# A change to a kernel

A Trainium2 kernel in raw Bass. Each change is traced through the code before it is run; then its result is given, and at the end why.

## The inputs

From the reference program:

~~~python
D_MODEL = 1024
BATCH = 1
SEQ = 256
DEPTH = 1
DEC_BATCH = 8
DEC_SEQ = 4
PAST_LEN = 256
PAGE_SIZE = 128
HEAD_DIM = 64
DSA_GROUPS = ((128, 1), (512, 4), (2048, 16))
DSA_HEADS = 4
DSA_BLOCK = 128
MOBA_HEADS = 4
MOBA_BLOCK = 256
MOBA_TOPK = 3
MOBA_Q_CHUNK = 64
ROT_DIM = HEAD_DIM // 4
ROPE_THETA = 500000.0
D_FF = -(-8 * D_MODEL // (3 * 256)) * 256
N_DSA_GROUPS = len(DSA_GROUPS)
DSA_WIDTH = N_DSA_GROUPS * DSA_HEADS * HEAD_DIM
DSA_OUT = DSA_HEADS * HEAD_DIM
MOBA_WIDTH = MOBA_HEADS * HEAD_DIM
W_IN_SPLITS = [DSA_WIDTH, 2 * DSA_WIDTH, 3 * DSA_WIDTH, 3 * DSA_WIDTH + MOBA_WIDTH,
               3 * DSA_WIDTH + 2 * MOBA_WIDTH, 3 * DSA_WIDTH + 3 * MOBA_WIDTH,
               3 * DSA_WIDTH + 3 * MOBA_WIDTH + D_MODEL]
W_IN_COLS = 3 * DSA_WIDTH + 3 * MOBA_WIDTH + 2 * D_MODEL
LN_EPS = 1e-5
ALPHA = (2 * DEPTH) ** 0.25
BETA = (8 * DEPTH) ** -0.25
kernel_name = "dilated_moba_gated_deepnorm_decoder_step"
_drawn_inputs = setup_inputs
def setup_inputs(seed: int = 0) -> dict:
    key = jax.random.key(seed)
    ks = jax.random.split(key, 24)
    f32 = jnp.float32
    nrm = lambda k, shape, s: jax.random.normal(k, shape, f32) * s
    n_pages = PAST_LEN // PAGE_SIZE
    n_used = DEC_BATCH * n_pages
    n_phys = n_used + max(1, n_used // 4)
    page_table = jax.random.permutation(ks[0], n_phys)[:n_used].reshape(DEC_BATCH, n_pages).astype(jnp.int32)
    lw = [min(w, PAST_LEN) for w, _ in DSA_GROUPS]
    return {
        'x_prompt': nrm(ks[1], (BATCH, SEQ, D_MODEL), 1.0),
        'x_sample': nrm(ks[2], (DEC_BATCH, DEC_SEQ, D_MODEL), 1.0),
        'cache_kv_a0': nrm(ks[3], (DEPTH, DEC_BATCH, lw[0], 2, DSA_HEADS, HEAD_DIM), 1.0),
        'cache_kv_a1': nrm(ks[4], (DEPTH, DEC_BATCH, lw[1], 2, DSA_HEADS, HEAD_DIM), 1.0),
        'cache_kv_a2': nrm(ks[5], (DEPTH, DEC_BATCH, lw[2], 2, DSA_HEADS, HEAD_DIM), 1.0),
        'cache_kv_b': nrm(ks[6], (DEPTH, n_phys, PAGE_SIZE, 2, MOBA_HEADS, HEAD_DIM), 1.0),
        'page_table': page_table,
        'c_prompt': nrm(ks[7], (BATCH, D_MODEL), 1.0),
        'c_sample': nrm(ks[8], (DEC_BATCH, D_MODEL), 1.0),
        'w_ada': nrm(ks[9], (DEPTH, D_MODEL, 6 * D_MODEL), 0.5 * D_MODEL ** -0.5),
        'b_ada': nrm(ks[10], (DEPTH, 6 * D_MODEL), 0.02),
        'w_in': nrm(ks[11], (DEPTH, D_MODEL, W_IN_COLS), D_MODEL ** -0.5),
        'w_pa': nrm(ks[12], (DEPTH, DSA_OUT, D_MODEL), DSA_OUT ** -0.5),
        'w_pb': nrm(ks[13], (DEPTH, MOBA_WIDTH, D_MODEL), MOBA_WIDTH ** -0.5),
        'w_o': nrm(ks[14], (DEPTH, D_MODEL, D_MODEL), BETA * D_MODEL ** -0.5),
        'ln1_g': 1.0 + nrm(ks[15], (DEPTH, D_MODEL), 0.02),
        'ln1_b': nrm(ks[16], (DEPTH, D_MODEL), 0.02),
        'w_up': nrm(ks[17], (DEPTH, D_MODEL, 2 * D_FF), D_MODEL ** -0.5),
        'w_down': nrm(ks[18], (DEPTH, D_FF, D_MODEL), BETA * D_FF ** -0.5),
        'ln2_g': 1.0 + nrm(ks[19], (DEPTH, D_MODEL), 0.02),
        'ln2_b': nrm(ks[20], (DEPTH, D_MODEL), 0.02),
    }
def setup_inputs(seed=0):
    import zlib
    import numpy as np
    out = dict(_drawn_inputs(seed))
    spreads = {}
    factors = {'cache_kv_b': 6.395, 'ln1_g': 7.707, 'ln1_b': 7.771, 'ln2_g': 8.014, 'ln2_b': 8.339}
    for name, (base, spread) in spreads.items():
        noise = np.random.default_rng([zlib.crc32(name.encode()), seed]).standard_normal(out[name].shape)
        drawn = base * np.exp(spread * noise) if base else spread * noise
        out[name] = __import__('jax').numpy.asarray(drawn.astype(out[name].dtype))
    for name, factor in factors.items():
        out[name] = (out[name] * factor).astype(out[name].dtype)
    return out
~~~

## The kernel

This version passes the check below. Parts that the changes do not touch are left out, as marked.

~~~python
import math
from contextlib import ExitStack
import concourse.bass as bass
from concourse import mybir
from concourse.alu_op_type import AluOpType as ALU
F32 = mybir.dt.float32
F32R = mybir.dt.float32r
ACT = mybir.ActivationFunctionType
D = 1024
KT = D // 128
PROMPT = 256
DEC_B, DEC_T = 8, 4
SAMPLE = DEC_B * DEC_T
# ... lines 14 to 17 left out
E = 64
# ... lines 19 to 24 left out
BUF = tuple(min(w, PAST) for w in WIN)
ALPHA = 2.0 ** 0.25
EPS = 1e-5
SCALE = E ** -0.5
NEG = -1.0e30
RAW = 3
# ... lines 31 to 65 left out
def sample_mask():
    import numpy as np
    b, _, t = row_of(np.arange(128))
# ... lines 69 to 76 left out
    own = new_b[None, :] == b[:, None]
# ... lines 78 to 93 left out
C_END = C_SEL + SAMPLE
# ... lines 95 to 140 left out
N_ADA_BEFORE = [sum(ada_chunk(m) is not None for m in range(n)) for n in range(DOWN0 + 13)]
# ... lines 142 to 144 left out
class Count:
    def __init__(self, sem):
        self.sem, self.n = sem, 0
    def up(self, ins):
        ins.then_inc(self.sem, 1)
        self.n = self.n + 1
# ... lines 151 to 161 left out
    return sum(len(heads) for _, _, heads in UNITS[:u])
def keys_of(u):
    br, t, _ = UNITS[u]
# ... lines 165 to 167 left out
def build(nc, x_prompt, x_sample, cache_a, cache_rows, cache_b, page_table, c_prompt, c_sample, w_ada, b_ada, w_in,
          w_pa, w_pb, w_o, ln1_g, ln1_b, w_up, w_down, ln2_g, ln2_b, const,
          y_prompt, y_sample, kv_prompt, kv_sample):
# ... lines 171 to 173 left out
    def sb(name, shape, dt=F32, offset=None):
        size = 4
        for n in shape[1:]:
            size *= n
        if offset is None:
            offset = at[0]
            at[0] += (size + 31) // 32 * 32
        return nc.alloc_sbuf_tensor_at(name, list(shape), dt, offset=offset), offset
    xT, _ = sb("xT", [128, KT, TOK])
    act_hi, _ = sb("act_hi", [128, KT, TOK], F32R)
    act_lo, _ = sb("act_lo", [128, KT, TOK], F32R)
    raw, _ = sb("raw", [128, RAW, 2048])
    w_hi, _ = sb("w_hi", [128, SPLIT, 1024], F32R)
    w_lo, _ = sb("w_lo", [128, SPLIT, 1024], F32R)
    cst, _ = sb("cst", [128, C_END])
    qkvg, o_qkvg = sb("qkvg", [128, 32, TOK])
    kvin, _ = sb("kvin", [128, 2, 6, 256])
    kT, o_kT = sb("kT", [128, 1664])
    qz, o_qz = sb("qz", [128, 4, 2, 4, 48])
    tok, o_tok = sb("tok", [128, 3, 2, 1024])
    tmp, o_tmp = sb("tmp", [128, 3840])
    o_tokens, o_otok = sb("o_tokens", [128, 2, 2, 256])
    q_rows, _ = sb("q_rows", [128, 4, 2, 128], F32, o_otok)
    mod, _ = sb("mod", [128, 48, 9])
    rowbuf, _ = sb("rowbuf", [128, 3, 256])
# ... lines 199 to 205 stand in the diff
    s_prb, _ = sb("s_prb", [128, 832], F32, o_tmp + 832 * 4)
    s_prbT, _ = sb("s_prbT", [128, 10, 128], F32, o_qz)
    kc_a, _ = sb("kc_a", [128, 2, 704], F32, o_kT)
    kc_b, _ = sb("kc_b", [128, 2, 704], F32, o_tmp)
    newk, _ = sb("newk", [128, 2, 4, SAMPLE], F32, o_kT + 2 * 704 * 4)
    assert 2 * 704 + 2 * 4 * SAMPLE <= 1664
    msk, _ = sb("msk", [128, 768], F32, o_tmp)
    prb, _ = sb("prb", [128, 2, 768], F32, o_tmp + 768 * 4)
    prbT, _ = sb("prbT", [128, 2, 768], F32, o_tmp + 3 * 768 * 4)
    oT_hi, _ = sb("oT_hi", [128, 4, TOK], F32R, o_kT)
    oT_lo, _ = sb("oT_lo", [128, 4, TOK], F32R, o_qz)
    assert 4 * TOK <= 2 * 832 and 4 * TOK <= 4 * 2 * 4 * 48
# ... lines 218 to 224 stand in the diff
    rstd, _ = sb("rstd", [128, TOK], F32, o_tmp + 4 * TOK * 4)
    h_t, _ = sb("h_t", [128, 2, TOK], F32, o_tmp + 5 * TOK * 4)
    k_early, _ = sb("k_early", [128, 6, 256], F32, o_qkvg + 24 * TOK * 4)
    k_late, _ = sb("k_late", [128, 6, 256], F32, o_tmp + 3 * 768 * 4)
    v_more, _ = sb("v_more", [128, 6, 256], F32, o_kT)
    o_masked, _ = sb("o_masked", [128, 2, 512], F32, o_qkvg + 8 * TOK * 4)
    gated, _ = sb("gated", [128, 4, TOK], F32, o_tmp)
    shift, _ = sb("shift", [128, TOK], F32, o_tmp)
    off_mean, _ = sb("off_mean", [128, TOK], F32, o_tmp + TOK * 4)
    off_sq, _ = sb("off_sq", [128, TOK], F32, o_tmp + 2 * TOK * 4)
# ... lines 235 to 241 stand in the diff
    assert at[0] <= nc.sbuf_usable_end
    psum = nc.alloc_psum_tensor("psum", [128, 8, 512], F32)
    def sem(name):
        return nc.alloc_semaphore(name)
    const_in, x_in, c_in, rows_in, pages_in = sem("const_in"), sem("x_in"), sem("c_in"), sem("rows_in"), sem("pages_in")
    ln_rows_in = sem("ln_rows_in")
# ... lines 248 to 250 left out
    stored_k, stored_v, y_stored = sem("stored_k"), sem("stored_v"), sem("y_stored")
    hi_ready, lo_ready, half_used = sem("hi_ready"), sem("lo_ready"), sem("half_used")
    acc_free = [sem("acc_free0"), sem("acc_free1")]
    turned_c, turned_rows, turned_x = sem("turned_c"), sem("turned_rows"), sem("turned_x")
# ... lines 255 to 276 left out
    centred = sem("centred")
    centred_s, h2s_ready, pool_step, x1_scaled = (sem(n) for n in ("centred_s", "h2s_ready", "pool_step", "x1_scaled"))
    x1_ready, h2_ready, h2_hi, h2_lo = (sem(n) for n in ("x1_ready", "h2_ready", "h2_hi", "h2_lo"))
# ... lines 280 to 287 stand in the diff
        extra = sum(1 for m in (PAB0, PAB0 + 1) if m % RAW == slot and n >= m)
        return 16 * (n // RAW + 1 + extra)
    UP_PAIRS = 3
# ... lines 291 to 307 left out
        place, _ = kv_place(b, kind)
# ... lines 309 to 322 left out
    def split_hi(act, nb, slot4, rslot, hh, need, by_rows=False):
# ... lines 324 to 329 left out
        nc.scalar.activation(part(w_hi, slot4, by_rows), raw_half(rslot, hh, by_rows), ACT.Copy).then_inc(hi_ready, 1)
    def split_lo(dve, nb, slot4, rslot, hh, by_rows=False):
        dve.wait_ge(hi_ready, nb + 1)
        nc.vector.tensor_tensor(part(w_lo, slot4, by_rows), raw_half(rslot, hh, by_rows),
                                part(w_hi, slot4, by_rows).bitcast(F32), ALU.subtract).then_inc(lo_ready, 1)
# ... lines 335 to 352 left out
    PAB_BANK = (0, 1, 6, 3)
    SHIFT_BLOCKS = 2
# ... lines 355 to 360 stand in the diff
    def _(sp):
        sp.dma_start(cst[:, 0:C_COS], const[:, 0:C_COS]).then_inc(const_in, 16)
# ... lines 363 to 370 left out
        def load(n, slot, src, dst):
            free_slot(n)
            sp.dma_start(dst, src).then_inc(raw_in[slot], 16)
# ... lines 374 to 376 left out
        for n in range(MIX0):
            load_ada(n)
            if n == 0:
# ... lines 380 to 385 stand in the diff
        def load_kv(b, kind):
            s = kv_in[kv_place(b, kind)[0]]
            sp.dma_start(kv_tiles(b, kind, 0)[:, 0, :], cache_a[0][b, :, kind, :]).then_inc(s, 16)
            sp.dma_start(kv_tiles(b, kind, 1, 2), cache_a[1][b, :, kind, :].rearrange("(n p) c -> p n c", p=128)).then_inc(s, 16)
            src = cache_a[2][b, :, kind, :].rearrange("(g r) c -> g r c", r=16)[:, 0:4, :]
            sp.dma_start(kv_tiles(b, kind, 5)[0:64, 0, :], src).then_inc(s, 16)
# ... lines 392 to 395 left out
        def load_static(n):
# ... lines 397 to 401 left out
            elif n < WO0:
                j = n - PAB0
                dst = raw[:, n % RAW, :].rearrange("p (k n) -> p k n", k=4)
                load(n, n % RAW, w_pa_v[:, :, 512 * j:512 * j + 512], dst[:, 0:2, :])
                sp.dma_start(dst[:, 2:4, :], w_pb_v[:, :, 512 * j:512 * j + 512]).then_inc(raw_in[n % RAW], 16)
# ... lines 407 to 413 left out
        for n in range(MIX0, GATE0):
            c = (n - MIX0) // 2
            if n == MIX0:
# ... lines 417 to 419 left out
                sp.dma_start(cst[:, C_COS:C_MS], const[:, C_COS:C_MS]).then_inc(tables_in, 16)
# ... lines 421 to 425 left out
            if n == MIX0 + 9:
                sp.dma_start(cst[:, C_MS:C_END], const[:, C_MS:C_END]).then_inc(masks_in, 16)
# ... lines 428 to 455 left out
        with sp.Fori(1, UP_TRIPS) as i:
            for k in range(6):
# ... lines 458 to 460 left out
                sp.sem_inc(sp_past, 1)
# ... lines 462 to 464 left out
        for n in range(DOWN0, DOWN0 + 12):
            c, hcol = (n - DOWN0) % 6, (n - DOWN0) // 6
# ... lines 467 to 482 stand in the diff
    def mm3(out, hi_l, lo_l, hi_r, lo_r, start, stop):
        nc.tensor.matmul(out, hi_l, hi_r, start=start, stop=False, skip_group_check=True)
        nc.tensor.matmul(out, hi_l, lo_r, start=False, stop=False, skip_group_check=True)
        return nc.tensor.matmul(out, lo_l, hi_r, start=False, stop=stop, skip_group_check=True)
    def unit_mm(pe, nb, slot, bank, rhs_ready=None, before=0):
        pe.wait_ge(lo_ready, nb + 1)
        wh, wl = part(w_hi, slot, False), part(w_lo, slot, False)
        for k in range(KT):
            if rhs_ready is not None:
                pe.wait_ge(rhs_ready, before + k + 1)
            mm = mm3(psum[:, bank, 0:TOK], wh[:, k, :], wl[:, k, :], act_hi[:, k, :], act_lo[:, k, :], k == 0, k == KT - 1)
# ... lines 494 to 496 left out
    def ada_mm(pe, n):
        i, slot, bank = N_ADA_BEFORE[n], n % RAW, ada_bank(N_ADA_BEFORE[n])
# ... lines 499 to 501 left out
        for k in range(KT):
            q = 32 * (k % 4)
            mm = nc.tensor.matmul(psum[q:q + 32, bank, 0:256], c_z[:, k, :], raw8(slot)[:, k, :], start=(k < 4), stop=(k >= 4),
                                  skip_group_check=True)
        mm.then_inc(ada_used, 1)
    def ada_turn(pe, i):
        pe.wait_ge(ada_row, i + 1)
        for hh in range(2):
            mm = nc.tensor.matmul(psum[:, ada_bank(i), 256 + 9 * hh:256 + 9 * hh + 9], rowbuf[:, i % 3, 128 * hh:128 * hh + 128],
                                  cst[:, C_ADA:C_ADA + 9], start=True, stop=True, skip_group_check=True)
# ... lines 512 to 515 left out
    def _(pe):
        pe.wait_ge(const_in, 16)
        pe.wait_ge(c_in, 32)
# ... lines 519 to 526 stand in the diff
                for k in range(KT):
                    mm = nc.tensor.transpose(psum[:, 1 + 2 * t + k // 4, 128 * (k % 4):128 * (k % 4) + 128],
                                             x_tok[:, t, 128 * k:128 * k + 128], ident)
                    if k % 4 == 3:
                        mm.then_inc(turned_x, 1)
            for k in range(KT):
                mm = nc.tensor.transpose(psum[:, 0, SAMPLE * k:SAMPLE * k + SAMPLE],
                                         x_tok[0:SAMPLE, 2, 128 * k:128 * k + 128], cst[0:SAMPLE, 0:SAMPLE])
# ... lines 535 to 553 left out
        for j in range(8):
# ... lines 555 to 558 left out
            for kind in range(2):
                bank = 2 * (1 - j % 2) + kind
# ... lines 561 to 571 left out
                nc.tensor.transpose(psum[0:SAMPLE, bank, 256:384], qkvg[:, blk, PROMPT:TOK], ident).then_inc(tok_turned, 1)
# ... lines 573 to 575 left out
        def keys_turn(i):
            half, hp, q = i // 8, i // 4 % 2, i % 4
# ... lines 578 to 584 left out
            for n, (tile, nr, _) in enumerate(kv_pieces()):
                bank = 4 + 2 * (q % 2) + (n >= 3)
# ... lines 587 to 590 left out
        def sample_scores(quad):
            half, hp = quad // 2, quad % 2
# ... lines 593 to 596 left out
            for g, (c0, n, bank, o0) in enumerate(KEY_COLS):
                for q in range(4):
                    mm = nc.tensor.matmul(psum[32 * q:32 * q + 32, bank, o0:o0 + n], qz[:, g, hp, q, 16 * half:16 * half + 32],
                                          keys_at(q)[:, c0:c0 + n], start=(quad == 0 and g in (0, 2)), stop=(quad == 3),
                                          skip_group_check=True)
            mm.then_inc(scored_s, 1)
        def new_scores():
            pe.wait_ge(new_keys, 24)
            for g, (bank, o0) in enumerate(NEW_AT):
                for hp in range(2):
                    nc.tensor.matmul(psum[:, bank, o0:o0 + SAMPLE], q_rows[:, g, hp, :], newk[:, hp, g, :], start=False, stop=(hp == 1),
                                     skip_group_check=True)
# ... lines 609 to 629 left out
        def sample_values(half):
            if half == 1:
                pe.wait_ge(masked_s, 1)
            for g in range(4):
                nc.tensor.matmul(psum[:, 7, 256 * (g // 3):256 * (g // 3) + 256], s_prbT[0:SAMPLE, 6 + g, :],
                                 tok[0:SAMPLE, 2, 1, 256 * g:256 * g + 256], start=(g == 0), stop=False,
                                 skip_group_check=True)
# ... lines 637 to 645 left out
        def prompt_scores(u):
# ... lines 647 to 650 left out
            for i, h in enumerate(heads):
                p0, c0 = E * (h % 2), 512 * i
                for g in ((0, 1, 2) if br == 0 else (3,)):
                    mm = nc.tensor.matmul(psum[:, 2 + c0 // 512, c0 % 512:c0 % 512 + nk],
                                          qkvg[p0:p0 + E, q_blk(g, h // 2), 128 * t:128 * t + 128],
                                          qkvg[p0:p0 + E, k_blk(g, h // 2), 0:nk], start=True, stop=True,
                                          skip_group_check=True)
# ... lines 658 to 670 left out
        def prompt_values(u):
# ... lines 672 to 677 left out
            for i, h in enumerate(heads):
                for g in groups:
                    for kb in range(t + 1):
                        mm = nc.tensor.matmul(psum[:, 6, E * i:E * i + E], prbT[:, u % 2, 128 * n:128 * n + 128],
                                              tok[:, kb, 1, 256 * g + E * h:256 * g + E * h + E],
                                              start=(g == groups[0] and kb == 0), stop=(g == groups[-1] and kb == t),
                                              skip_group_check=True)
# ... lines 685 to 712 left out
        for f in range(4):
            for half in range(2):
                mm = nc.tensor.matmul(psum[:, 7, SAMPLE * f:SAMPLE * f + SAMPLE], o_masked[:, half, 128 * f:128 * f + 128],
                                      cst[:, C_SEL:C_SEL + SAMPLE], start=(f == 0 and half == 0), stop=(half == 1),
                                      skip_group_check=True)
# ... lines 718 to 753 left out
        for m in range(KT):
            pe.wait_ge(*((gated_ready, 13 + m) if m < 2 else (z_ready, m - 1)))
            unit_mm(pe, H_WO + m, (H_WO + m) % SPLIT, m % 2, merged_lo if m == 0 else None)
            if m == SHIFT_BLOCKS:
                for k in range(SHIFT_BLOCKS):
                    pe.wait_ge(z_ready, k + 1)
                    mm = ones_mm(2, xT, k, k == 0, k == SHIFT_BLOCKS - 1)
# ... lines 761 to 769 left out
        def up_pair(j, first=False):
            for q in range(4):
                nb = j * 4 + (H_UP + q)
                if q < 2 and first:
                    pe.wait_ge(z_ready, KT)
# ... lines 775 to 784 left out
        with pe.Fori(1, UP_TRIPS) as i:
            for k in range(UP_PAIRS):
                up_pair(i * 3 + k)
# ... lines 788 to 801 stand in the diff
            for k in range(2):
                c = 512 * k + 128 * m
                mm = mm3(psum[:, 4 * hcol + m, 0:TOK], wh[:, c:c + 128], wl[:, c:c + 128],
# ... lines 805 to 824 left out
        for m in range(4):
            for kk in range(FT - 6, FT, 2):
# ... lines 827 to 833 stand in the diff
        act.wait_ge(c_zero, 1)
        nc.scalar.activation(c_z[:, :, 0:9], psum[:, 0, 0:72].rearrange("p (k c) -> p k c", c=9), ACT.Silu).then_inc(c_ready, 1)
        def ada_rows(i):
            act.wait_ge(ada_used, i + 1)
            nc.scalar.activation(rowbuf[:, i % 3, :], psum[:, ada_bank(i), 0:256], ACT.Copy).then_inc(ada_row, 1)
        def h_leading(k):
            act.wait_ge(h_ready, k + 1)
            nc.scalar.activation(act_hi[:, k, :], qkvg[:, k, :], ACT.Copy).then_inc(h_hi, 1)
        for i in range(N_ADA0):
            ada_rows(i)
            if i == 4:
                for j in range(2):
                    act.wait_ge(turned_x, j + 1)
                    nc.scalar.activation(xT[:, 4 * j:4 * j + 4, 0:128], psum[:, 1 + j, :].rearrange("p (k c) -> p k c", c=128),
                                         ACT.Copy).then_inc(x_ready_act, 1)
# ... lines 849 to 856 left out
        for c in range(MIX_N):
            for hh in range(2):
# ... lines 859 to 861 left out
                if c in ROPED:
                    act.wait_ge(half_used, nb + 1)
                    nc.scalar.activation(qkvg[:, 2 * c + hh, :], psum[:, hh, 0:TOK], ACT.Copy).then_inc(evicted, 1)
# ... lines 865 to 868 left out
        for j in range(8):
            act.wait_ge(tok_turned, 2 * j + 1)
            bank = 2 * (1 - j % 2)
            nc.scalar.activation(tok[:, 0:2, 1, 128 * j:128 * j + 128],
                                 psum[:, bank, 0:256].rearrange("p (t c) -> p t c", t=2), ACT.Copy)
            nc.scalar.activation(tok[0:SAMPLE, 2, 1, 128 * j:128 * j + 128], psum[0:SAMPLE, bank, 256:384],
                                 ACT.Copy).then_inc(v_tok, 1)
        for i in range(16):
# ... lines 877 to 879 left out
            nc.scalar.activation(keys_at(i % 4)[:, 0:384], psum[:, 4 + 2 * (i % 2), 0:384], ACT.Copy).then_inc(kt_x, 1)
            if i in (5, 7):
                hi_static(act, H_GATE + i // 2)
        for br, (c0, c1) in enumerate(((0, 544), (544, 832))):
            act.wait_ge(max_s, br + 1)
            nc.scalar.activation(s_prb[:, c0:c1], s_msk[:, c0:c1], ACT.Exp, bias=small[:, 4 + br:5 + br], scale=SCALE,
                                 accum_out=small[:, 6 + br:7 + br]).then_inc(exp_s, 1)
        def softmax_exp(u):
# ... lines 888 to 891 left out
            for i in range(len(UNITS[u][2])):
                r, n = rows_before(u) + i, keys_of(u)
                act.wait_ge(maxed, r + 1)
                nc.scalar.activation(prb[:, u % 2, i * n:i * n + n], msk[:, i * n:i * n + n], ACT.Exp,
                                     bias=small[:, 16 + r:17 + r], scale=SCALE, accum_out=small[:, 32 + r:33 + r]).then_inc(exped, 1)
# ... lines 897 to 904 left out
        for s in range(16):
# ... lines 906 to 913 left out
            if s == 2:
                for n0, n1, rows_n, turned_n in ((0, 3, 128, 1), (3, 4, 64, 1), (4, 6, 128, 2), (6, 8, SAMPLE, 2), (8, 10, SAMPLE, 3)):
                    act.wait_ge(probT_turned, turned_n)
                    c0 = 128 * (n0 % 4)
                    src = psum[0:rows_n, 4 + n0 // 4, c0:c0 + 128 * (n1 - n0)].rearrange("p (k c) -> p k c", c=128)
# ... lines 919 to 977 left out
        nc.scalar.activation(off_mean[:], psum[:, 3, 0:TOK], ACT.Copy).then_inc(off_ready, 1)
        nc.scalar.activation(off_sq[:], psum[:, 3, 0:TOK], ACT.Square).then_inc(off_ready, 1)
        act.wait_ge(var_ready, 1)
        nc.scalar.activation(rstd[:], off_sq[:], ACT.Sqrt, bias=cst[:, C_EPS:C_EPS + 1]).then_inc(std_ready, 1)
# ... lines 982 to 984 left out
        for m in range(KT):
            act.wait_ge(h2_ready, m + 1)
            nc.scalar.activation(act_hi[:, m, 0:PROMPT], h2_t[:, m, 0:PROMPT], ACT.Identity,
                                 bias=mod[:, 24 + m, 0:1]).then_inc(h2_hi, 1)
            if m == 2:
                act.wait_ge(h2s_ready, 1)
                nc.scalar.activation(act_hi[:, :, PROMPT:TOK], h2_t[:, :, PROMPT:TOK], ACT.Copy).then_inc(h2_hi, 1)
        hi_static(act, H_UP + 2)
        hi_static(act, H_UP + 3)
        def up_pair(j, k, i):
            for q in range(4):
# ... lines 996 to 1006 left out
                if q >= 2:
                    fi = j * 2 + (q - 2)
                    act.wait_ge(f_ready, fi + 1)
                    nc.scalar.activation(block_at(f_hi, fi), f_t[:, q - 2, :], ACT.Copy).then_inc(f_hi_ready, 1)
        for j in range(3):
            up_pair(j, j, 0)
            if j == 1:
                act.wait_ge(x1_scaled, 1)
                for m in range(KT):
                    nc.scalar.activation(xT[:, m, :], xT[:, m, :], ACT.Identity, bias=lnp[:, 72 + m:73 + m],
                                         scale=lnp[:, 64 + m:65 + m]).then_inc(x1_ready, 1)
# ... lines 1018 to 1020 left out
        for j in range(UP_PAIRS * UP_TRIPS, PAIRS):
            up_pair(j, 0, 0)
# ... lines 1023 to 1042 stand in the diff
        def link(ins):
# ... lines 1044 to 1049 stand in the diff
        for c in (8, 32):
            link(V.tensor_scalar_add(lnp[:, c:c + 8], lnp[:, c:c + 8], 1.0))
        def ada_add(i):
            a = ADA_FIRST[i] if i < N_ADA0 else i
            dve.wait_ge(ada_turned, i + 1)
            V.tensor_tensor(mod[:, 2 * a:2 * a + 2, :], psum[:, ada_bank(i), 256:274].rearrange("p (h c) -> p h c", h=2),
                            lnp[:, 2 * a:2 * a + 2].unsqueeze(2).broadcast_to([128, 2, 9]), ALU.add).then_inc(ada_mod, 1)
        def modulate_samples(dst, src, k, sh, sc):
            by_b = lambda i: mod[:, 8 * i + k:8 * i + k + 2, 1:9].unsqueeze(3).broadcast_to([128, 2, DEC_B, DEC_T])
            d4 = dst[:, k:k + 2, PROMPT:TOK].rearrange("p k (b t) -> p k b t", t=DEC_T)
            s4 = src[:, k:k + 2, PROMPT:TOK].rearrange("p k (b t) -> p k b t", t=DEC_T)
            link(V.tensor_tensor(d4, s4, by_b(sc), ALU.mult))
            link(V.tensor_tensor(d4, d4, by_b(sh), ALU.add))
        def modulate_prompt(dst, src, m, sh, sc, done):
            V.tensor_scalar(dst[:, m, 0:PROMPT], src[:, m, 0:PROMPT], mod[:, 8 * sc + m, 0:1], mod[:, 8 * sh + m, 0:1],
                            ALU.mult, ALU.add).then_inc(done, 1)
        def rest_of(src, m, leading, done):
            dve.wait_ge(leading, m + 1)
            V.tensor_tensor(act_lo[:, m, :], src[:, m, :], act_hi[:, m, :].bitcast(F32), ALU.subtract).then_inc(done, 1)
        def modulate_pair(p):
            dve.wait_ge(ada_mod, 2 * p + 2)
            modulate_samples(qkvg, xT, 2 * p, 0, 1)
            modulate_prompt(qkvg, xT, 2 * p, 0, 1, h_ready)
            modulate_prompt(qkvg, xT, 2 * p + 1, 0, 1, h_ready)
        for i in range(N_ADA0):
            ada_add(i)
            if i == 4:
# ... lines 1077 to 1081 left out
                V.tensor_copy(xT[:, :, PROMPT:TOK], psum[:, 0, 0:256].rearrange("p (k c) -> p k c", c=SAMPLE)).then_inc(x_ready_dve, 1)
# ... lines 1083 to 1097 left out
        def rope_first(ru, hh, turn):
# ... lines 1099 to 1101 left out
            V.tensor_tensor(rope_t[:, hh, :], rope_t[:, hh, :], cst[:, C_SIN:C_SIN + TOK], ALU.mult).then_inc(sin_done, 1)
# ... lines 1103 to 1126 left out
        for j in range(8):
            dve.wait_ge(tok_turned, 2 * j + 2)
            bank = 3 - 2 * (j % 2)
# ... lines 1130 to 1133 left out
        for g in range(4):
            for hp in range(2):
                for h2 in range(2):
                    dst = qz[E * h2:E * h2 + E, g, hp, :, :].rearrange("p q (s c) -> p q s c", c=16)
                    dst = dst[:, :, 0:3:2, 8 * hp + 4 * h2:8 * hp + 4 * h2 + 4]
                    src = qkvg[E * h2:E * h2 + E, q_blk(g, hp), PROMPT:TOK].rearrange("p (s q t) -> p q s t", s=2, t=4)
# ... lines 1140 to 1142 left out
        for i in range(16):
# ... lines 1144 to 1149 left out
            if i == 9:
                dve.wait_ge(ada_mod, N_ADA0 + MIX_N)
                gain, bias = (lnp[:, c:c + 8].unsqueeze(2).broadcast_to([128, 8, 9]) for c in (48, 56))
# ... lines 1153 to 1156 left out
        for j, (c0, c1, bank, o0) in enumerate(((0, 448, 2, 0), (448, 544, 3, 0), (544, 832, 3, 96))):
# ... lines 1158 to 1163 left out
        def softmax_max(u):
# ... lines 1165 to 1171 left out
            for i in range(len(heads)):
                r = rows_before(u) + i
                src = psum[:, 2:4, :].rearrange("p b c -> p (b c)")[:, 512 * i:512 * i + n]
# ... lines 1175 to 1194 left out
        def own_rows(half):
# ... lines 1196 to 1199 left out
            for br in range(2):
                ins = V.tensor_tensor(o_masked[:, half, 256 * br:256 * br + 256].rearrange("p (j e) -> p j e", e=E),
# ... lines 1202 to 1236 left out
        for h in range(4):
            dve.wait_ge(gate_ready, (1, 3, 3, 5)[h])
            for m in range(4):
# ... lines 1240 to 1247 left out
                dst = gated[:, m, :] if h % 2 else qkvg[:, blk, :]
# ... lines 1249 to 1284 left out
        for m in range(KT + 1):
            if m in (4, 6):
                dve.wait_ge(centred, m // 2 - 1)
            if m < KT:
                V.scalar_tensor_tensor(h2_t[:, m, 0:PROMPT], xT[:, m, 0:PROMPT], mod[:, 32 + m, 0:1], rstd[:, 0:PROMPT],
                                       ALU.mult, ALU.mult).then_inc(h2_ready, 1)
            if m == 3:
                dve.wait_ge(h2_hi, 4)
                V.tensor_tensor(act_lo[:, :, PROMPT:TOK], h2_t[:, :, PROMPT:TOK], act_hi[:, :, PROMPT:TOK].bitcast(F32),
                                ALU.subtract).then_inc(h2_lo, 1)
# ... lines 1295 to 1304 left out
        def up_pair(j, k):
            for q in range(4):
                nb = j * 4 + (H_UP + q)
                fi = j * 2 + (q - 2)
                if q >= 2:
# ... lines 1310 to 1313 left out
                    V.tensor_tensor(f_t[:, q - 2, :], psum[:, q % 2, 0:TOK], silu_t[:, q - 2, :], ALU.mult).then_inc(f_ready, 1)
# ... lines 1315 to 1318 left out
                if q >= 2:
                    dve.wait_ge(f_hi_ready, fi + 1)
                    V.tensor_tensor(block_at(f_lo, fi), f_t[:, q - 2, :], block_at(f_hi, fi).bitcast(F32), ALU.subtract).then_inc(f_lo_ready, 1)
# ... lines 1322 to 1328 left out
        dve.wait_ge(x1_ready, KT)
# ... lines 1330 to 1339 left out
        second(0)
        for nb in range(H_DOWN + 11, LAST + 1):
# ... lines 1342 to 1396 stand in the diff
        nc.gpsimd.memset(qz[:], 0.0).then_inc(qz_zero, 1)
        nc.gpsimd.memset(q_rows[:], 0.0).then_inc(qz_zero, 1)
        def cos_mult(blk, ru):
            pool.wait_ge(evicted, ru + 1)
            nc.gpsimd.tensor_tensor(block_at(qkvg, blk), block_at(qkvg, blk), cst[:, C_COS:C_COS + TOK], ALU.mult).then_inc(cos_done, 1)
# ... lines 1402 to 1411 left out
        for h2 in range(2):
            pool.wait_ge(new_keys, 8 * h2 + 8)
            for g in range(4):
                for hp in range(2):
                    dst = q_rows[E * h2:E * h2 + E, g, hp, :].rearrange("p (q s c) -> p q s c", s=2, c=16)
                    src = qkvg[E * h2:E * h2 + E, q_blk(g, hp), PROMPT:TOK].rearrange("p (s q t) -> p q s t", s=2, t=4)
                    nc.gpsimd.tensor_copy(dst[:, :, :, 8 * hp + 4 * h2:8 * hp + 4 * h2 + 4], src).then_inc(new_keys, 1)
        pool.wait_ge(new_keys, 24)
        nc.gpsimd.tensor_scalar(xT[:], xT[:], ALPHA, None, ALU.mult).then_inc(x_scaled, 1)
        for kind, turned_to, done in ((0, k_tok, stored_k), (1, v_tok, stored_v)):
            pool.wait_ge(turned_to, 8)
            for g in range(4):
                lo = PROMPT - (min(WIN[g], PROMPT) if g < 3 else PROMPT)
                cols = slice(256 * g, 256 * g + 256)
                dst = kv_prompt[g].rearrange("(t p) s c -> p t s c", p=128)
                pool.dma_start(dst[:, :, kind, :], tok[:, lo // 128:2, kind, cols]).then_inc(done, 16)
                dst = kv_sample[g][:, (BUF[g] - DEC_T if g < 3 else 0):, 256 * kind:256 * kind + 256]
                src = tok[0:SAMPLE, 2, kind, 256 * g:256 * g + 256]
                pool.dma_start(dst, src).then_inc(done, 16)
        for m in range(KT):
            pool.wait_ge(gated_ready, 8 * (m // 4) + 4 + m % 4 + 1)
            nc.gpsimd.tensor_tensor(qkvg[:, m, :], qkvg[:, m, :], gated[:, m % 4, :], ALU.add).then_inc(merged, 1)
        pool.wait_ge(shift_ready, 1)
        for m in SHIFT_ORDER:
            if m < 4:
                pool.wait_ge(z_ready, m + 1)
            nc.gpsimd.tensor_tensor(xT[:, m, :], xT[:, m, :], shift[:], ALU.subtract).then_inc(shifted, 1)
        steps = Count(pool_step)
        def step(ins):
            steps.up(ins)
            pool.wait_ge(pool_step, steps.n)
        xs, hs = xT[:, :, PROMPT:TOK], h2_t[:, :, PROMPT:TOK]
        xs4, hs4 = (v.rearrange("p k (b t) -> p k b t", t=DEC_T) for v in (xs, hs))
        by_token = lambda v: v[:, PROMPT:TOK].unsqueeze(1).broadcast_to([128, KT, SAMPLE])
        by_batch = lambda i: mod[:, 8 * i:8 * i + 8, 1:9].unsqueeze(3).broadcast_to([128, KT, DEC_B, DEC_T])
        pool.wait_ge(off_ready, 1)
        nc.gpsimd.tensor_tensor(xs, xs, by_token(off_mean), ALU.subtract).then_inc(centred_s, 1)
        def centre(m):
            x2 = xT[:, m:m + 2, 0:PROMPT]
            nc.gpsimd.tensor_tensor(x2, x2, off_mean[:, 0:PROMPT].unsqueeze(1).broadcast_to([128, 2, PROMPT]),
                                    ALU.subtract).then_inc(centred, 1)
# ... lines 1453 to 1455 left out
        step(nc.gpsimd.tensor_tensor(hs, xs, by_token(rstd), ALU.mult))
        step(nc.gpsimd.tensor_tensor(hs4, hs4, by_batch(4), ALU.mult))
        nc.gpsimd.tensor_tensor(hs4, hs4, by_batch(3), ALU.add).then_inc(h2s_ready, 1)
        centre(6)
        pool.wait_ge(centred, 2)
        pool.wait_ge(h2_ready, KT)
# ... lines 1462 to 1481 stand in the diff
_OUTS = [(1, PROMPT, D), (DEC_B, DEC_T, D)] + \
        [(1, 1, min(w, PROMPT), 2, 4, E) for w in WIN] + [(1, 1, PROMPT, 2, 4, E)] + \
        [(1, DEC_B, b, 2, 4, E) for b in BUF] + [(1, DEC_B, DEC_T, 2, 4, E)]
def kernel(**inputs):
# ... lines 1486 to 1498 left out
    build(nc, a["x_prompt"], a["x_sample"],
# ... lines 1500 to 1503 left out
          a["w_pb"][0], a["w_o"][0], a["ln1_g"], a["ln1_b"], a["w_up"][0], a["w_down"][0], a["ln2_g"], a["ln2_b"], const,
# ... lines 1505 to 1509 left out
~~~

## The check

Each version is built for the chip and then run in the instruction-level simulator with its race detector on. The run must end, and the outputs must be finite and agree with the reference within bounds. A version can fail by a data race, a semaphore race, a deadlock, NaN or inf, wrong values, a read of memory that it has not written, or a refusal by the build. The simulator fills memory that was never written with NaN and refuses most reads of bytes that still belong to an earlier tile. The race detector takes semaphore waits and drains, with what follows from them, as order. Queue order serves between TensorE's matmuls and transposes, except in the row-tile case below; on another engine it does not order a compute instruction's write after an earlier compute instruction's read, whatever the distance. It also counts as data races, when nothing orders them, two engines on one PSUM bank and 32-partition quadrant, reads included; two matmuls from different row tiles of one tiling mode into one bank and quadrant; and two Pool instructions in which different Q7 cores both read or both write the same 16 partitions, the cores being counted from each operand's start partition. A wait on an engine's compute instruction covers its earlier compute instructions. Most reads of SBUF or PSUM bytes last written under another tensor's name are refused, padding included.

## Change 1, to the kernel above

~~~diff
--- before.py
+++ after.py
@@ -199,7 +199,7 @@
     mod_t, _ = sb("mod_t", [128, 8, 9])
     c_z, _ = sb("c_z", [128, KT, 32])
     small, _ = sb("small", [128, 128])
-    rows, _ = sb("rows", [64, 128])
+    rows, _ = sb("rows", [72, 128])
     pages, _ = sb("pages", [1, DEC_B * N_PAGES], mybir.dt.int32)
     x_tok, _ = sb("x_tok", [128, 3, D], F32, o_tok)
     s_msk, _ = sb("s_msk", [128, 832], F32, o_tmp)
@@ -218,7 +218,9 @@
     f_hi, _ = sb("f_hi", [128, FT, TOK], F32R, o_qkvg)
     f_lo, _ = sb("f_lo", [128, FT, TOK], F32R, o_qkvg + FT * TOK * 4)
     assert o_qkvg + 2 * FT * TOK * 4 <= o_tok
-    ln_rows, _ = sb("ln_rows", [128, 2, D], F32, o_tok)
+    gain_bias, _ = sb("gain_bias", [2, D], F32, o_tok)
+    diag, _ = sb("diag", [128, KT, 128], F32, o_tok + D * 4)
+    stat_rows, _ = sb("stat_rows", [2, 3, 128], F32, o_tok + 5 * D * 4)
     y_tok, _ = sb("y_tok", [128, 3, D], F32, o_tok + 2 * D * 4)
     silu_t, _ = sb("silu_t", [128, 2, TOK], F32, o_tmp)
     f_t, _ = sb("f_t", [128, 2, TOK], F32, o_tmp + 2 * TOK * 4)
@@ -235,7 +237,7 @@
     h2_t, _ = sb("h2_t", [128, KT, TOK], F32, o_qkvg + 16 * TOK * 4)
     rope_t, _ = sb("rope_t", [128, 2, TOK], F32, o_tmp)
     ctok, _ = sb("ctok", [9, D], F32, o_tmp)
-    lnp, _ = sb("lnp", [128, 80])
+    lnp, _ = sb("lnp", [128, 88])
     st6, _ = sb("st6", [128, 3, 4, 6])
     ident = cst[:, C_ID:C_ID + 128]
     ones = cst[:, C_ONE:C_ONE + 128]
@@ -280,8 +282,9 @@
     silu_ready, f_ready, f_hi_ready, f_lo_ready = sem("silu_ready"), sem("f_ready"), sem("f_hi_ready"), sem("f_lo_ready")
     down_done, z2_ready, z2_turned = sem("down_done"), sem("z2_ready"), sem("z2_turned")
     masks_in, new_keys = sem("masks_in"), sem("new_keys")
-    z2_kept, y_scaled, y_gained, y_done_pool = sem("z2_kept"), sem("y_scaled"), sem("y_gained"), sem("y_done_pool")
-    var2, std2, rs2, y_norm, y_done = sem("var2"), sem("std2"), sem("rs2"), sem("y_norm"), sem("y_done")
+    z2_seen, z2_gained, gain_ready, diag_ready = sem("z2_seen"), sem("z2_gained"), sem("gain_ready"), sem("diag_ready")
+    var2, std2, rs2, stat_turned, stat_kept = sem("var2"), sem("std2"), sem("rs2"), sem("stat_turned"), sem("stat_kept")
+    y_full, y_done, y_done_act = sem("y_full"), sem("y_done"), sem("y_done_act")
     dve_link = Count(sem("dve_link"))
     sp_past = sem("sp_past")
     def raw_need(n, slot):
@@ -355,6 +358,13 @@
     SHIFT_ORDER = (4, 5, 6, 7, 0, 1, 2, 3)
     SUM_ORDER = (4, 0, 1, 2, 3, 5, 6, 7)
     SUMS_AFTER = {5: (0, 1), 6: (2, 3, 4), 7: (5,)}
+    GAINED_BANK = ((0, 1, 2), (6, 7, 4))
+    STAT_BANK = (3, 5, 3)
+    def z2_at(t, q):
+        if q < 2:
+            return t, 256 * q
+        n = t + 3 * (q - 2)
+        return 3 + n // 2, 256 * (n % 2)
     AHEAD = SPLIT
     block = ctx.enter_context(nc.Block())
     @block.sync
@@ -380,6 +390,7 @@
                 sp.dma_start(rows[0:48, :], b_ada.rearrange("a (j p) -> (a j) p", p=128)).then_inc(rows_in, 16)
                 sp.dma_start(rows[48:56, :], ln1_g.rearrange("a (j p) -> (a j) p", p=128)).then_inc(rows_in, 16)
                 sp.dma_start(rows[56:64, :], ln1_b.rearrange("a (j p) -> (a j) p", p=128)).then_inc(rows_in, 16)
+                sp.dma_start(rows[64:72, :], ln2_g.rearrange("a (j p) -> (a j) p", p=128)).then_inc(rows_in, 16)
             if n == 2:
                 sp.dma_start(x_tok[:, 0:2, :], x_prompt.rearrange("a (t p) d -> p (a t) d", p=128)).then_inc(x_in, 16)
                 sp.dma_start(x_tok[0:SAMPLE, 2, :], x_sample.rearrange("b t d -> (b t) d")).then_inc(x_in, 16)
@@ -467,16 +478,13 @@
             nk = min(4, FT - 4 * c)
             dst = raw[:, n % RAW, 0:512 * nk].rearrange("p (k n) -> p k n", k=nk)
             load(n, n % RAW, w_down_v[:, 4 * c:4 * c + nk, 512 * hcol:512 * hcol + 512], dst)
-        def store_prompt(t, c0, done):
-            sp.wait_ge(done, t + 1)
-            sp.dma_start(y_prompt[0, 128 * t:128 * t + 128, c0:c0 + 512], y_tok[:, t, c0:c0 + 512]).then_inc(y_stored, 16)
-        store_prompt(0, 512, y_done)
-        store_prompt(0, 0, y_done_pool)
-        store_prompt(1, 512, y_done)
-        sp.wait_ge(y_done, 3)
-        sp.dma_start(y_sample.rearrange("b t d -> (b t) d"), y_tok[0:SAMPLE, 2, :]).then_inc(y_stored, 16)
-        store_prompt(1, 0, y_done_pool)
-        sp.wait_ge(y_stored, 16 * 5)
+        for t in range(3):
+            nt = 128 if t < 2 else SAMPLE
+            for c0, done in ((0, y_done_act), (512, y_done)):
+                dst = y_prompt[0, 128 * t:128 * t + 128, c0:c0 + 512] if t < 2 else y_sample.rearrange("b t d -> (b t) d")[:, c0:c0 + 512]
+                sp.wait_ge(done, t + 1)
+                sp.dma_start(dst, y_tok[0:nt, t, c0:c0 + 512]).then_inc(y_stored, 16)
+        sp.wait_ge(y_stored, 16 * 6)
         sp.wait_ge(stored_k, 16 * N_POOL_STORES)
         sp.wait_ge(stored_v, 16 * N_POOL_STORES)
         sp.wait_ge(moved, 16 * 3 * DEC_B)
@@ -519,8 +527,8 @@
         for k in range(KT):
             mm = nc.tensor.transpose(psum[:, 0, 9 * k:9 * k + 9], ctok[:, 128 * k:128 * k + 128], cst[0:9, 0:9])
         mm.then_inc(turned_c, 1)
-        pe.wait_ge(rows_in, 48)
-        nc.tensor.transpose(psum[:, 1, 0:64], rows[:, :], cst[0:64, 0:64]).then_inc(turned_rows, 1)
+        pe.wait_ge(rows_in, 64)
+        nc.tensor.transpose(psum[:, 1, 0:72], rows[:, :], cst[0:72, 0:72]).then_inc(turned_rows, 1)
         def turn_x():
             pe.wait_ge(x_in, 32)
             for t in range(2):
@@ -788,14 +796,29 @@
         for j in range(UP_PAIRS * UP_TRIPS, PAIRS):
             up_pair(j)
         def z2_turn(m):
-            if m == 4:
-                pe.wait_ge(z2_kept, 3)
             pe.wait_ge(z2_ready, max(m + 1, 4))
             for t in range(3):
                 nt = 128 if t < 2 else SAMPLE
-                bank, c = (t, 128 * (m % 4)) if m < 6 else (3 + t, 128 * (m - 6))
+                bank, c0 = z2_at(t, m // 2)
+                c = c0 + 128 * (m % 2)
                 nc.tensor.transpose(psum[0:nt, bank, c:c + 128],
                                     xT[:, m, 128 * t:128 * t + nt], ident).then_inc(z2_turned, 1)
+        def z2_gain(t, half):
+            nt = 128 if t < 2 else SAMPLE
+            for m in range(4 * half, 4 * half + 4):
+                c = 128 * (m % 4)
+                nc.tensor.matmul(psum[0:nt, GAINED_BANK[half][t], c:c + 128], xT[:, m, 128 * t:128 * t + nt], diag[:, m, :],
+                                 start=(m % 4 == 0), stop=False, skip_group_check=True)
+        def stats_turn(t):
+            nt = 128 if t < 2 else SAMPLE
+            pe.wait_ge(std2, t + 1)
+            nc.tensor.transpose(psum[0:2, STAT_BANK[t], 0:nt], small[0:nt, 50 + 2 * t:52 + 2 * t], cst[0:nt, 0:nt]).then_inc(stat_turned, 1)
+        def y_sums(t):
+            nt = 128 if t < 2 else SAMPLE
+            pe.wait_ge(stat_kept, t + 1)
+            for half in range(2):
+                nc.tensor.matmul(psum[0:nt, GAINED_BANK[half][t], :], stat_rows[:, t, 0:nt], gain_bias[:, 512 * half:512 * half + 512],
+                                 start=False, stop=True, skip_group_check=True).then_inc(y_full, 1)
         def down_mm(hcol, kk, m):
             nb = H_DOWN + 11 * hcol + kk // 2
             wh, wl = w_hi[:, nb % SPLIT, :], w_lo[:, nb % SPLIT, :]
@@ -827,7 +850,23 @@
                 down_mm(1, kk, m)
             if m >= 1:
                 z2_turn(4 + m - 1)
+            if m == 1:
+                pe.wait_ge(diag_ready, KT)
+                for t in range(3):
+                    pe.wait_ge(z2_seen, t + 1)
+                    z2_gain(t, 0)
         z2_turn(7)
+        pe.wait_ge(gain_ready, 1)
+        z2_gain(0, 1)
+        z2_gain(1, 1)
+        stats_turn(0)
+        pe.wait_ge(var2, 3)
+        stats_turn(1)
+        y_sums(0)
+        z2_gain(2, 1)
+        stats_turn(2)
+        y_sums(1)
+        y_sums(2)
     @block.scalar
     def _(act):
         act.wait_ge(turned_c, 1)
@@ -1023,20 +1062,32 @@
         for nb in range(H_DOWN, LAST + 1):
             hi_static(act, nb + AHEAD)
         act.wait_ge(ln_rows_in, 32)
-        for t in range(3):
-            nt = 128 if t < 2 else SAMPLE
-            act.wait_ge(z2_turned, 10 + t)
-            nc.scalar.activation(y_tok[0:nt, t, 0:512], psum[0:nt, t, :], ACT.Copy).then_inc(z2_kept, 1)
+        nc.scalar.activation(gain_bias[0:1, :], gain_bias[0:1, :], ACT.Copy, scale=-1.0).then_inc(gain_ready, 1)
         nc.scalar.activation(small[:, 70:71], cst[:, C_EPS:C_EPS + 1], ACT.Sqrt)
-        for t in range(3):
+        def deviation(t):
             nt = 128 if t < 2 else SAMPLE
             act.wait_ge(var2, t + 1)
-            nc.scalar.activation(small[0:nt, 60 + t:61 + t], small[0:nt, 51 + 2 * t:52 + 2 * t], ACT.Sqrt,
+            nc.scalar.activation(small[0:nt, 51 + 2 * t:52 + 2 * t], small[0:nt, 51 + 2 * t:52 + 2 * t], ACT.Sqrt,
                                  bias=cst[0:nt, C_EPS:C_EPS + 1]).then_inc(std2, 1)
-        for t in range(2):
+        def stats_copy(t):
+            nt = 128 if t < 2 else SAMPLE
+            act.wait_ge(stat_turned, t + 1)
+            nc.scalar.activation(stat_rows[:, t, 0:nt], psum[0:2, STAT_BANK[t], 0:nt], ACT.Copy).then_inc(stat_kept, 1)
+        def first_columns(t):
+            nt = 128 if t < 2 else SAMPLE
+            act.wait_ge(y_full, 2 * t + 1)
             act.wait_ge(rs2, t + 1)
-            nc.scalar.activation(y_tok[:, t, 0:512], y_tok[:, t, 0:512], ACT.Identity,
-                                 bias=small[:, 66 + t:67 + t], scale=small[:, 63 + t:64 + t]).then_inc(y_norm, 1)
+            nc.scalar.activation(y_tok[0:nt, t, 0:512], psum[0:nt, GAINED_BANK[0][t], :], ACT.Copy,
+                                 scale=small[0:nt, 60 + t:61 + t]).then_inc(y_done_act, 1)
+        deviation(0)
+        stats_copy(0)
+        deviation(1)
+        stats_copy(1)
+        deviation(2)
+        stats_copy(2)
+        first_columns(0)
+        first_columns(1)
+        first_columns(2)
     @block.vector
     def _(dve):
         V = nc.vector
@@ -1044,6 +1095,7 @@
             dve_link.up(ins)
             dve.wait_ge(dve_link.sem, dve_link.n)
         dve.wait_ge(turned_rows, 1)
+        V.tensor_copy(lnp[:, 80:88], psum[:, 1, 64:72])
         V.tensor_copy(lnp[:, 0:64], psum[:, 1, 0:64]).then_inc(rows_ready, 1)
         dve.wait_ge(rows_ready, 1)
         link(V.tensor_scalar(lnp[:, 64:80], lnp[:, 48:64], ALPHA, None, ALU.mult))
@@ -1342,55 +1394,39 @@
             lo_static(dve, nb + AHEAD)
         def piece(t, q):
             nt = 128 if t < 2 else SAMPLE
-            src = y_tok[0:nt, t, 256 * q:256 * q + 256] if q < 2 else psum[0:nt, t + 3 * (q - 2), 0:256]
-            dve_link.up(V.bn_stats(st6[0:nt, t, q, :], src))
+            bank, c = z2_at(t, q)
+            return dve_link.up(V.bn_stats(st6[0:nt, t, q, :], psum[0:nt, bank, c:c + 256]))
         for t in range(3):
-            dve.wait_ge(z2_kept, t + 1)
+            dve.wait_ge(z2_turned, 3 * 3 + t + 1)
             piece(t, 0)
             piece(t, 1)
+            dve.wait_ge(dve_link.sem, dve_link.n)
+            dve.sem_inc(z2_seen, 1)
         second(1, 0, 3)
         for t in range(3):
-            dve.wait_ge(z2_turned, 3 * 5 + t + 1)
+            dve.wait_ge(z2_turned, 3 * 5 + 3)
             piece(t, 2)
         second(1, 3, 4)
         def inverse_std(t):
             nt = 128 if t < 2 else SAMPLE
             dve.wait_ge(std2, t + 1)
-            link(V.reciprocal(small[0:nt, 63 + t:64 + t], small[0:nt, 60 + t:61 + t]))
-            if t < 2:
-                V.scalar_tensor_tensor(small[:, 66 + t:67 + t], small[:, 50 + 2 * t:51 + 2 * t], -1.0, small[:, 63 + t:64 + t],
-                                       ALU.mult, ALU.mult).then_inc(rs2, 1)
+            V.reciprocal(small[0:nt, 60 + t:61 + t], small[0:nt, 51 + 2 * t:52 + 2 * t]).then_inc(rs2, 1)
+        def last_columns(t):
+            nt = 128 if t < 2 else SAMPLE
+            dve.wait_ge(y_full, 2 * t + 2)
+            dve.wait_ge(rs2, t + 1)
+            V.tensor_scalar(y_tok[0:nt, t, 512:D], psum[0:nt, GAINED_BANK[1][t], :], small[0:nt, 60 + t:61 + t], None,
+                            ALU.mult).then_inc(y_done, 1)
         for t in range(3):
             nt = 128 if t < 2 else SAMPLE
-            dve.wait_ge(z2_turned, 3 * 7 + t + 1)
+            dve.wait_ge(z2_turned, 3 * 7 + (1, 3, 3)[t])
             piece(t, 3)
             dve.wait_ge(dve_link.sem, dve_link.n)
             V.bn_aggr(small[0:nt, 50 + 2 * t:52 + 2 * t], st6[0:nt, t, :, :].rearrange("p a b -> p (a b)")).then_inc(var2, 1)
-            if t >= 1:
-                inverse_std(t - 1)
-        dve.wait_ge(ln_rows_in, 32)
-        dve.wait_ge(var2, 3)
-        def gained(t, own):
-            nt = 128 if t < 2 else SAMPLE
-            mean = small[0:nt, 50 + 2 * t:51 + 2 * t]
-            halves_of_row = lambda v: v[:, 512:D].rearrange("p (a c) -> p a c", a=2)
-            V.scalar_tensor_tensor(halves_of_row(y_tok[0:nt, t, :]), psum[0:nt, t:t + 4:3, 0:256], mean,
-                                   halves_of_row(ln_rows[0:nt, 0, :]), ALU.subtract, ALU.mult).then_inc(y_scaled, 1)
-            if own:
-                V.scalar_tensor_tensor(y_tok[0:nt, t, 0:512], y_tok[0:nt, t, 0:512], mean, ln_rows[0:nt, 0, 0:512],
-                                       ALU.subtract, ALU.mult).then_inc(y_scaled, 1)
-        def biased(t, c0, scaled):
-            nt = 128 if t < 2 else SAMPLE
-            dve.wait_ge(y_scaled, scaled)
-            V.scalar_tensor_tensor(y_tok[0:nt, t, c0:D], y_tok[0:nt, t, c0:D], small[0:nt, 63 + t:64 + t],
-                                   ln_rows[0:nt, 1, c0:D], ALU.mult, ALU.add).then_inc(y_done, 1)
-        gained(0, False)
-        inverse_std(2)
-        biased(0, 512, 1)
-        gained(1, False)
-        gained(2, True)
-        biased(1, 512, 2)
-        biased(2, 0, 4)
+        for t in range(3):
+            inverse_std(t)
+        for t in range(3):
+            last_columns(t)
     @block.gpsimd
     def _(pool):
         nc.gpsimd.memset(c_z[:], 0.0).then_inc(c_zero, 1)
@@ -1462,20 +1498,15 @@
         nc.gpsimd.tensor_tensor(xT[:], xT[:], rstd[:].unsqueeze(1).broadcast_to([128, KT, TOK]), ALU.mult).then_inc(x1_scaled, 1)
         pool.wait_ge(stored_k, 16 * N_POOL_STORES)
         pool.wait_ge(stored_v, 16 * N_POOL_STORES)
-        pool.dma_start(ln_rows[:, 0, :], ln2_g.broadcast_to([128, D])).then_inc(ln_rows_in, 16)
-        pool.dma_start(ln_rows[:, 1, :], ln2_b.broadcast_to([128, D])).then_inc(ln_rows_in, 16)
+        pool.dma_start(gain_bias[0:1, :], ln2_g).then_inc(ln_rows_in, 16)
+        pool.dma_start(gain_bias[1:2, :], ln2_b).then_inc(ln_rows_in, 16)
+        for m in range(KT):
+            nc.gpsimd.tensor_scalar(diag[:, m, :], ident, lnp[:, 80 + m:81 + m], None, ALU.mult).then_inc(diag_ready, 1)
         with pool.Fori(0, DEC_B) as b:
             pool.wait_ge(half_used, b * 5 + H_UP)
             for g in range(3):
                 pool.dma_start(kv_sample[g][bass.ds(b, 1), 0:BUF[g] - DEC_T, :],
                                cache_rows[g][bass.ds(b, 1), DEC_T:BUF[g], :]).then_inc(moved, 16)
-        pool.wait_ge(ln_rows_in, 32)
-        for t in range(2):
-            y = y_tok[:, t, 0:512]
-            pool.wait_ge(y_norm, t + 1)
-            nc.gpsimd.tensor_tensor(y, y, ln_rows[:, 0, 0:512], ALU.mult).then_inc(y_gained, 1)
-            pool.wait_ge(y_gained, t + 1)
-            nc.gpsimd.tensor_tensor(y, y, ln_rows[:, 1, 0:512], ALU.add).then_inc(y_done_pool, 1)
     ctx.close()
 _INS = ["x_prompt", "x_sample", "cache_kv_a0", "cache_kv_a1", "cache_kv_a2", "cache_kv_b", "page_table", "c_prompt", "c_sample",
         "w_ada", "b_ada", "w_in", "w_pa", "w_pb", "w_o", "ln1_g", "ln1_b", "w_up", "w_down", "ln2_g", "ln2_b"]
~~~

### Trace

1. The hunks, in order.
- `rows` grows to 72 partitions.
- `ln_rows` gives way to `gain_bias`, `diag` and `stat_rows`, all laid over `tok`.
- `lnp` grows to 88 columns.
- Nine tail semaphores become twelve.
- `GAINED_BANK`, `STAT_BANK` and `z2_at` assign PSUM banks 0 to 7.
- A fourth DMA increments `rows_in`.
- Six stores of `y_tok` run on `y_done_act` and `y_done`, and `y_stored` is awaited at 96.
- PE waits `rows_in` 64 and transposes 72 columns into bank 1.
- `z2_turn` drops the `z2_kept` wait and uses `z2_at`; `z2_gain`, `stats_turn` and `y_sums` are added.
- PE tail: the calls, with waits on `diag_ready`, `z2_seen`, `gain_ready`, `var2`.
- ACT tail: negated gain row, in-place Sqrt, stat copies, first 512 columns.
- DVE copies `lnp[:, 80:88]`.
- DVE tail: pieces read from PSUM, `z2_seen`, new `z2_turned` counts, last columns.
- Pool loads `gain_bias`, builds `diag`, and loses its tail.

2. Rows path. Four DMAs give 4 × 16 = 64, the value PE awaits. The copy into `lnp[:, 80:88]` stands before the copy that increments `rows_ready`, and a wait on a compute instruction covers the engine's earlier compute instructions. Pool reads those columns after `pool.wait_ge(h2_ready, KT)`, a later DVE increment, so writer and reader are ordered.

3. Aliases in `tok` (24576 bytes per partition). `gain_bias` takes 0 to 4096, `diag` 4096 to 8192, `y_tok` 8192 to 20480, `stat_rows` 20480 to 22016. None overlap. Are the old readers of `tok` finished? Pool writes after the `stored_k` and `stored_v` waits. ACT writes `stat_rows` and `y_tok` after `act.wait_ge(ln_rows_in, 32)`. DVE writes `y_tok` after `y_full`, which follows `gain_ready`. Each new name is written in full over the range later read: both rows of `gain_bias`, eight blocks of `diag`, `stat_rows[:, t, 0:nt]`. SBUF grows by 32 bytes, from `lnp`.

4. Arithmetic. The bank receives z·g from `diag`, then mean·(−g) + std·b from `y_sums`, with `small[:, 50+2t]` the mean and `small[:, 51+2t]` the deviation after the in-place Sqrt. Scaling by 1/std gives (z − mean)·g/std + b, the layer norm. On the flags, the Trainium skill, "PSUM — Partial Sum Buffer", states that a start clears the written-bits of the whole bank on the quadrants written. So m%4 = 0 clears, m%4 = 1 to 3 overwrite on clear bits in disjoint columns, and `y_sums` with `start=False` adds. No other start hits a gained bank in between: the stat transposes use banks 3 and 5.

5. The map of `z2_at`. `z2_turned` counts 3m + t + 1.
- m = 0 to 3: bank t.
- m = 4, 5 (q = 2): t0 bank 3 from column 0, t1 bank 3 from 256, t2 bank 4 from 0; counts 13 to 18.
- m = 6, 7 (q = 3): t0 has n = 3, bank 4 from 256; t1 n = 4, bank 5 from 0; t2 n = 5, bank 5 from 256; counts 19 to 24.
`down_mm(1, kk, m)` fills bank 4 + m. The body of `second` is left out; the wait `max(m + 1, 4)` for block m and the arguments `(1, 0, 3)`, `(1, 3, 4)` show `z2_ready` at 7 after the first call and 8 after the second. `z2_turn(4)` writes bank 4 after `z2_ready` 5, which frees that bank of its down sums. Bank 5 is first written at m = 6, after 7.

6. First pieces. `piece(t, 0)` and `piece(t, 1)` read bank t after counts 10, 11, 12, the last transposes into banks 0, 1, 2. `z2_gain(t, 0)` overwrites bank t after `z2_seen` t + 1, and that increment comes after `dve.wait_ge(dve_link.sem, dve_link.n)`, hence after completion of the reads. The dropped `z2_kept` wait guarded banks 0 to 2 at m = 4, which that turn no longer writes.

7. The q = 2 pieces against `z2_turn(6)`. DVE runs `second(1, 0, 3)`, then `dve.wait_ge(z2_turned, 3 * 5 + 3)`, which is 18, then reads bank 3 twice and, in `piece(2, 2)`, `psum[0:32, 4, 0:256]`. PE, in loop trip m = 3, calls `z2_turn(6)`, whose only wait is `z2_ready` 7. Its t = 0 transpose, count 19, writes `psum[0:128, 4, 256:384]`. Both touch bank 4, quadrant 0. Is either ordered before the other? DVE has waited only for 18, so the write is not before the read. `z2_ready` 7 is raised inside `second(1, 0, 3)`, ahead of the pieces, and `z2_seen` 3 earlier still, so the read is not before the write. The next DVE increment that PE awaits and that would cover the read is `z2_ready` 8 in `second(1, 3, 4)`, which only `z2_turn(7)` awaits. The waits ahead of the `down_mm` calls are left out; the DVE splits printed as `lo_static` all come before the pieces. The same skill page says that different columns of one bank and quadrant still collide, and the check counts two engines there as a race. The earlier version read bank t in `piece(t, 2)` while m = 6 wrote banks 3 to 5. This pair is an unordered PSUM bank conflict.

8. The q = 3 pieces. t = 0 waits 22 and reads bank 4; counts 23 and 24 go to bank 5. t = 1 and 2 wait 24 for bank 5. `z2_gain(0, 1)` and `z2_gain(1, 1)` write banks 6 and 7 after `z2_ready` 8. `z2_gain(2, 1)` on bank 4 and `stats_turn(1)` on bank 5 stand behind `pe.wait_ge(var2, 3)`.

9. Bank 3 for the statistics. `stats_turn(0)` waits `std2` 1, which follows `var2` 1 and with it the q = 2 reads. `stats_turn(2)` reuses the bank after `y_sums(0)` has waited `stat_kept` 1, the completion of the ACT read.

10. Final reads and stores. `y_full` counts 2t + 1 for half 0 and 2t + 2 for half 1, matching the ACT and DVE waits; the banks are 0, 1, 2 and 6, 7, 4, each read by one engine after its last write. DVE waits its own `rs2` before using `small[:, 60+t]`. Six stores give 96.

11. Cycles. `var2` 3 needs `z2_turned` 24, issued before any `std2` wait on PE. `std2` 2 needs `stats_copy(0)`, hence `stat_turned` 1; `std2` 3 needs `stat_turned` 2, which needs `var2` 3 and `std2` 2. `z2_seen` needs only count 12. Every wait is met.

12. Operands. Pool touches SBUF only; each DVE instruction has at most one PSUM input; all new compute operands start at partition 0, so the two-row matmul stays in row tile 0. `ACT.Copy` with a pointer `scale` is new; the skill notes special operand handling for Copy and does not say whether this form is refused, which leaves a small chance of a build refusal.

13. Weighing. The values, counts and aliases hold. The fault of step 7 does not depend on the schedule, since no semaphore chain joins the DVE read of bank 4 in `piece(2, 2)` and transpose 19. The build refusal of step 12 is only a possibility. The forecast is a data race, a PSUM bank conflict on bank 4, quadrant 0.

Verdict before the run: it fails with a data race (chance of passing: 7 in 100).

### Result

The version failed with a data race.

~~~text
PsumBankConflict: PSUM bank conflict (core 0): PE WRITE(psum) and the earlier DVE READ(psum) both use PSUM bank 4, partitions 0-31, and nothing orders them: the earlier instruction is DVE instruction #522 and engine PE is only synchronized with DVE instructions through #519.
Prior Instruction I-6864 : DVE BNStats wait:S[z2_turned]>=18 out=[dt.float32@st6_105_set+60:[[72, 32], [1, 6]]] in=[dt.float32@psum_set+2048:[[4096, 32], [1, 256]]]  update:S[dve_link]++1
Current Instruction I-4753 :  PE Matmult wait:S[z2_ready]>=7 out=[dt.float32@psum_set+2304:[[4096, 128], [1, 128]]] in=[dt.float32@cst_55_set:[[3257, 128], [1, 128]], dt.float32@xT_49_set+1728:[[2304, 128], [1, 128]]] start_tensor_calc=True stop_tensor_calc=True is_transpose=True tile_size=(128, 128) tile_position=(0, 0)  update:S[z2_turned]++1
~~~

## Trying a fix

Step 7 found this. BNStats #522 is `piece(2, 2)`, reading bank 4 after `z2_turned` 18; I-4753 is transpose 19 of `z2_turn(6)`, gated only by `z2_ready` 7, and DVE is known through #519. A repair can make `z2_turn(6)` await completed q = 2 reads; extending `z2_seen` does so.

~~~diff
--- before.py
+++ after.py
@@ -797,4 +797,6 @@
             up_pair(j)
         def z2_turn(m):
+            if m == 6:
+                pe.wait_ge(z2_seen, 4)
             pe.wait_ge(z2_ready, max(m + 1, 4))
             for t in range(3):
@@ -1407,4 +1409,6 @@
             dve.wait_ge(z2_turned, 3 * 5 + 3)
             piece(t, 2)
+        dve.wait_ge(dve_link.sem, dve_link.n)
+        dve.sem_inc(z2_seen, 1)
         second(1, 3, 4)
         def inverse_std(t):
~~~

The fourth `z2_seen` increment follows completion of all three q = 2 reads, so transposes 19 to 24 come after them. There is no cycle: count 18 comes from `z2_turn(5)`, and the down matmuls for m = 3 are issued before the new wait. The earlier thresholds 1 to 3 stay ordered before increment 4. The remaining risk is a fault hidden later, such as `ACT.Copy` with a pointer scale or the two-row matmuls; both look sound. Chance of passing: 84 in 100.

The patched version passed the check.

The pass confirms that the wait on `z2_seen` 4 closes the reported pair, with no further fault found by the check; the patched version was not run on a chip. The patch cures the fault and keeps the new layout. It gives up the overlap of the q = 2 pieces with all block 6 transposes, though only the t = 0 one writes bank 4. The map in `z2_at` was another place to mend.

## Why change 1 failed

The rule is that two engines may not use one PSUM bank and quadrant without an order between them, even at disjoint columns. The check counts such a pair as a race, and the Trainium skill, "PSUM — Partial Sum Buffer", gives a collision error and mostly wrong read data for it, so a run on the chip could go wrong whenever the two overlap in time. Before the change, `piece(t, 2)` read bank t while m = 6 wrote banks 3 to 5.

The trace in hindsight. Step 7 decided it and holds. Step 5 took the `z2_ready` counts from the arguments of `second`, whose body is left out, and step 7 rested on the left-out waits ahead of the `down_mm` calls; the message bears out the missing order behind `z2_ready` 7, but does not show the count of 8. The doubt of step 12 is settled: `ACT.Copy` with a pointer `scale` was built, since the run reached the simulator, and the patched version passed with it. The trace named no second fault, and the passing run showed none.

To carry over. When a change packs several transposed pieces into shared PSUM banks, list for each bank and quadrant the reads and writes of PE, DVE and ACT, and check that semaphore waits, directly or through a chain, order every pair from two different engines, two reads included, even where the columns differ.
